# Transformer layer: windowed attention, gated convolution and top-two experts, prompt plus decode

A Trainium2 kernel in raw Bass, and a series of changes to it. Each change is traced through the code, then its result is given.

The kernel pipelines 17 token tiles (16 prompt tiles and one of 8 decode rows) through projection, banded attention with sinks, a 31-tap convolution branch, output projection and routing. Each engine has its own stream, and named semaphores order the streams; many of them count one per tile. The normalised rows go to `h_dram`, and the routed pairs are sorted into at most 63 blocks of 128 rows, each belonging to one expert. A ring of three weight and input buffers feeds those blocks: GpSimd gathers rows, TensorE multiplies, ScalarE and VectorE scale the result, and ScalarE stores it to `y_dram`. A last phase gathers two `y_dram` rows per token, adds them to the residual and normalises.

## The inputs

The reference program's inputs, by name, type and shape:

~~~text
x_prompt: float32 [1, 2048, 1024]
x_sample: float32 [8, 1, 1024]
cache_k: float32 [1, 8, 128, 2, 64]
cache_v: float32 [1, 8, 128, 2, 64]
state_conv: float32 [1, 8, 30, 512]
w_in: float32 [1, 1024, 1792]
b_in: float32 [1, 1792]
sinks: float32 [1, 8]
conv_w: float32 [1, 31, 512]
conv_b: float32 [1, 512]
ln_conv_g: float32 [1, 512]
ln_conv_b: float32 [1, 512]
w_out: float32 [1, 1024, 1024]
b_out: float32 [1, 1024]
ln1_g: float32 [1, 1024]
ln1_b: float32 [1, 1024]
w_router_group: float32 [1, 1024, 4]
w_router_expert: float32 [1, 1024, 4, 8]
w1: float32 [1, 32, 1024, 256]
w3: float32 [1, 32, 1024, 256]
w2: float32 [1, 32, 256, 1024]
ln2_g: float32 [1, 1024]
ln2_b: float32 [1, 1024]
~~~

## The kernel

This version passes the check below. Parts that the changes do not touch are left out, as marked.

~~~python
from contextlib import ExitStack
import numpy as np
import concourse.bass as bass
from concourse import mybir
F32 = mybir.dt.float32
I32 = mybir.dt.int32
U32 = mybir.dt.uint32
ALU = mybir.AluOpType
ACT = mybir.ActivationFunctionType
AX = mybir.AxisListType.X
P = 128
D = 1024
SEQ = 2048
DEC = 8
HEADS, KVH, HD = 8, 2, 64
G = HEADS // KVH
HALF = HD // 2
AD = HEADS * HD
KVD = KVH * HD
WIN = 128
CH = D - AD
TAPS = 31
IN = AD + 2 * KVD + 2 * CH
NG, EPG = 4, 8
NE = NG * EPG
FF = 256
EPS = 1e-5
ALPHA = 2.0 ** 0.25
SCALE = HD ** -0.5
NEG = -1e30
PAST = 16384
KD = D // P
CC = CH // P
NT = SEQ // P
TOK = SEQ + DEC
PAIRS = 2 * TOK
NB = (PAIRS + NE * (P - 1)) // P
RING = 3
assert NB % RING == 0
MAXC = -(-TOK // P)
NBT = 64
assert NB <= NBT
_c = {}
_n = 0
# ... lines 45 to 48 left out
NCONST = _n
def constants():
    c = np.zeros((P, NCONST), np.float32)
    def put(name, value):
        a, b = _c[name]
        c[:, a:b] = value
    i = np.arange(P)
    put("ident", np.eye(P, dtype=np.float32))
    put("before", (i[:, None] < i[None, :]).astype(np.float32))
    put("ones", 1.0)
    prev = np.where(i[None, :] > i[:, None], 0.0, NEG)
    cur = np.where(i[None, :] <= i[:, None], 0.0, NEG)
    put("band", np.concatenate([prev, cur], 1))
    put("band0", np.concatenate([np.full((P, P), NEG), cur], 1))
    put("iota", i[None, :])
    inv = np.float32(10000.0) ** (-np.arange(HALF, dtype=np.float32) / np.float32(HALF))
    pos = np.concatenate([np.arange(SEQ), np.full(P, PAST)]).astype(np.float32)
    ang = (pos[:, None] * inv.astype(np.float32)).astype(np.float32)
    table = np.concatenate([np.cos(ang), np.sin(ang)], 1).astype(np.float32)
    put("rope", table.reshape(NT + 1, P, 2 * HALF).transpose(1, 0, 2).reshape(P, -1))
    put("tok", np.arange(NT + 1)[None, :] * P + i[:, None])
    put("thresh", P * np.arange(MAXC)[None, :])
    put("mhalf", -0.5)
    return c
def after(eng, sem, tile, last=None, per=1):
    if isinstance(tile, int):
        if last is not None:
            tile = min(tile, last)
        if tile < 0:
            return
    eng.wait_ge(sem, (tile + 1) * per)
SEMS = """zlin_ok fill_out out1_ev const_in w_in_in w_out_in x_in xres_in convw_in pe_xT pe_inq pe_inkv pe_inca pe_incg pe_qT pe_kT pe_uT pe_scA
pe_scB pe_ptA pe_ptB pe_pvA pe_pvB pe_yN pe_zT pe_atT pe_out0 pe_out1 pe_hT pe_router pe_rank pe_cwT xT_ev
qT_ev kT_ev uT_ev hT_ev atT_ev ptA_ev ptB_ev z_ev inq_ev inkv_ev inca_ev incg_ev rope_q rope_k glu_sig u_ok
v_ok scA_ev nmA_ok expA_ok scB_ev nmB_ok expB_ok pv_ev es_ok l_ok tail_ok conv_ok cstat_ok cnm_ok zsig_ok
mixc_ok xres_ok out0_ev r_ok lstat_ok lnm_ok lz_ok lg_ok h_ok h_out ro_ev ro_nm ro_e1 ro_d ro_e2 onehot_ok
rk_ev cw_ok init_ok g_init k_out v_out u_out s_state s_k s_ks s_vs s_sinks s_u29 s_k127 s_v127 s_kc pe_sA
sA_ev pe_sB sB_ev pe_sC pe_sD sD_ev sm_ok s_exp s_p pe_sF s_fin tab_build pe_tab tab_ok eids_ok idx_ok0
idx_ok1 idx_ok2 xg_in0 xg_in1 xg_in2 w_ld0 w_ld1 w_ld2 y_out0 y_out1 y_out2 pe_xg pe_up pe_gT pe_dn xgT_ev
a_sig g_ok gT_ev y_ev0 y_ev1 ln2_in i_c0 i_c1 c_g0 c_g1 c_h0 c_h1 c_o0 c_o1 c_r c_st c_nm c_z c_m c_y
""".split()
def layer(nc, a, o, scratch):
    with ExitStack() as ctx:
        s = {n: ctx.enter_context(nc.semaphore(n)) for n in SEMS}
        def sb(name, cols, dt=F32, rows=P):
            return ctx.enter_context(nc.sbuf_tensor(name, [rows, cols], dt))
        def view(buf, **dims):
            names = list(dims)
            return buf.rearrange(f"p ({' '.join(names)}) -> p {' '.join(names)}", **dims)
        w_in_mem = sb("w_in_mem", KD * IN)
        w_out_mem = sb("w_out_mem", KD * D)
        const = sb("const", NCONST)
        C = {n: const[:, x:y] for n, (x, y) in _c.items()}
        ln_g = sb("ln_g", D)
        ln_b = sb("ln_b", D)
        b_in = sb("b_in", IN)
# ... lines 105 to 116 left out
        def take(cols):
            at = used[0]
            used[0] += cols
            assert used[0] <= work_cols, used[0]
            return work[:, at:at + cols]
# ... lines 122 to 142 left out
        smA = view(take(G * 2 * P), h=G, s=2 * P)
        smB = view(take(G * 2 * P), h=G, s=2 * P)
        ptA = view(take(G * 2 * P), h=G, w=2, t=P)
        ptB = view(take(G * 2 * P), h=G, w=2, t=P)
        attn = take(AD)
        mixT = view(take(KD * P), k=KD, t=P)
        xres = take(D)
        r = take(D)
        hT = view(take(D), k=KD, t=P)
        cw = view(take(CC * (TAPS + 3)), c=CC, j=TAPS + 3)
        sm = take(160)
        mx, nm, rs, es, dd, li = (sm[:, 8 * i:8 * i + 8] for i in range(6))
        cst6, cmv, crs, cnm, cve = sm[:, 48:54], sm[:, 54:56], sm[:, 56:57], sm[:, 57:58], sm[:, 58:59]
        lst, lmv, lrs, lnm, lve = sm[:, 60:72], sm[:, 72:74], sm[:, 74:75], sm[:, 75:76], sm[:, 76:77]
        lg8, g8, v8 = sm[:, 80:88], sm[:, 88:96], sm[:, 96:104]
        gidx, ngm, gsum, rd, re2, rr, pen = (sm[:, 104:105], sm[:, 105:106], sm[:, 106:107], sm[:, 107:108],
                                             sm[:, 108:109], sm[:, 109:110], sm[:, 112:116])
        eg4 = sm[:, 116:120]
        e2s, g2s, r2s = sm[:, 120:122], sm[:, 122:124], sm[:, 124:126]
        le = take(NE)
        oh1, oh2, ohs, rk = take(NE), take(NE), take(NE), take(NE)
        ttr_out = take(NE)
        tail = view(take(CC * (TAPS - 1)), c=CC, t=TAPS - 1)
        gi_u = sb("gi_u", 8, U32)
        zeros = sb("zeros", 256)
        ei_u = sb("ei_u", 8, U32)
        bank_T = ctx.enter_context(nc.psum_tensor("bank_T", [P, 1024], F32))
        bank_S = ctx.enter_context(nc.psum_tensor("bank_S", [P, 1024], F32))
        P0 = ctx.enter_context(nc.psum_tensor("P0", [P, 512], F32))
        P1 = ctx.enter_context(nc.psum_tensor("P1", [P, 512], F32))
        M0 = ctx.enter_context(nc.psum_tensor("M0", [P, 512], F32))
        M1 = ctx.enter_context(nc.psum_tensor("M1", [P, 512], F32))
        T8 = view(bank_T[:, :], k=KD, t=P)
        W = [w_in_mem[:, 0:6144], w_in_mem[:, 6144:12288], w_out_mem[:, 0:6144]]
        used[0] = 0
        xg = [take(D) for _ in range(RING)]
        xgT = view(take(D), k=KD, t=P)
        sg = take(FF)
        gs = take(FF)
        gu = take(FF)
        gT = view(take(FF), k=2, t=P)
        ye = take(RING * D)
        ge = [take(D), take(D)]
        table_g = take(NBT)
        tables_end = used[0]
        cum, startb, nblk = take(NE), take(NE), take(NE)
        cmpb = take(NE * MAXC)
        bexp = take(NBT * NE)
        bex = take(NBT)
# ... lines 192 to 208 left out
        chh = [take(D), take(D)]
        h_dram, y_dram = scratch
        ident = C["ident"]
        block = ctx.enter_context(nc.Block())
        ITER = (list(range(-1, 3)), (3, NT - 2), list(range(NT - 2, NT + 3)))
        def rows_of(tile):
            return DEC if isinstance(tile, int) and tile == NT else P
        def has(tile, last=NT):
            return not isinstance(tile, int) or 0 <= tile <= last
        def pipeline(eng, body, sample):
            for t in ITER[0]:
                body(t)
            with eng.Fori(*ITER[1]) as t:
                body(t)
            for t in ITER[2]:
                if t == NT:
                    sample()
                body(t)
        cwn = r[0:TAPS + 3, 0:CH]
        Ks = view(smA.rearrange("p h s -> p (h s)"), b=DEC, n=KVD)
        Vs = view(smB.rearrange("p h s -> p (h s)"), b=DEC, n=KVD)
        KsT = view(ptA.rearrange("p h w t -> p (h w t)"), b=DEC, s=WIN)
        state_n = view(ptB.rearrange("p h w t -> p (h w t)"), i=2, n=CH)
        ext = view(sb("ext", CC * DEC * TAPS)[:, :], c=CC, b=DEC, j=TAPS)
        prod = view(x[:, 0:CC * DEC * TAPS], c=CC, b=DEC, j=TAPS)
        smp = sb("smp", 480)
        qTs = view(smp[:, 0:32], g=G, b=DEC)
        sT = smp[:, 32:96]
        PTs = smp[:, 96:160]
        Ps = smp[0:64, 160:288]
        mix_s = view(smp[:, 288:320], g=G, b=DEC)
        conv_s = view(smp[:, 320:352], c=CC, b=DEC)
        s_mx, s_nm, s_rs, s_es, s_dd, s_li, s_ns = (smp[0:64, 352 + i:353 + i] for i in range(7))
        NROW = DEC * (TAPS - 1) // 2
        @block.sync
        def _(sp):
            sp.dma_start(const[:, :], a["consts"]).then_inc(s["const_in"], 16)
            sp.dma_start(x, a["x_prompt"][0:P, :]).then_inc(s["x_in"], 16)
            sp.dma_start(w_in, a["w_in"].rearrange("(p k) n -> p k n", k=KD)).then_inc(s["w_in_in"], 16)
            for kv in range(KVH):
                src = a["w_out"][0:AD, :].rearrange("(kv g d) n -> kv d g n", kv=KVH, g=G)[kv]
                sp.dma_start(w_out[kv * HD:(kv + 1) * HD, 0:G, :], src).then_inc(s["w_out_in"], 16)
            sp.dma_start(w_out[:, G:KD, :],
                         a["w_out"][AD:D, :].rearrange("(c p) n -> p c n", p=P)).then_inc(s["w_out_in"], 16)
            sp.wait_ge(s["g_init"], 1)
            first_free = PAIRS // P + 1
            unused = y_dram[first_free * P:, :].rearrange("(b p) (q n) -> b p q n", p=P, n=256)
            for b in range(NB - first_free):
                sp.dma_start(unused[b], zeros[:, :].unsqueeze(1).broadcast_to([P, D // 256, 256])).then_inc(s["fill_out"], 16)
            def step(t):
                if isinstance(t, int) and t == NT - 1:
                    after(sp, s["rope_k"], NT - 1)
                    sp.dma_start(o["new_k_prompt"], k_r).then_inc(s["k_out"], 16)
                    after(sp, s["inkv_ev"], NT - 1)
                    sp.dma_start(o["new_v_prompt"], v_next).then_inc(s["v_out"], 16)
                    after(sp, s["u_ok"], NT - 1)
                    sp.dma_start(o["new_conv_prompt"], u[P - TAPS + 1:P, :]).then_inc(s["u_out"], 16)
                if has(t + 2) and not (isinstance(t, int) and t + 2 < 1):
                    n = rows_of(t + 2)
                    after(sp, s["pe_xT"], t + 1)
                    src = a["x_sample"] if n == DEC else a["x_prompt"][bass.ds((t + 2) * P, P), :]
                    sp.dma_start(x[0:n, :], src).then_inc(s["x_in"], 16)
                if has(t - 1):
                    n = rows_of(t - 1)
                    after(sp, s["r_ok"], t - 2)
                    src = a["x_sample"] if n == DEC else a["x_prompt"][bass.ds((t - 1) * P, P), :]
                    sp.dma_start(xres[0:n, :], src).then_inc(s["xres_in"], 16)
                if has(t - 2):
                    n = rows_of(t - 2)
                    after(sp, s["h_ok"], t - 2)
                    dst = h_dram[SEQ:TOK, :] if n == DEC else h_dram[bass.ds((t - 2) * P, P), :]
                    sp.dma_start(dst, r[0:n, :]).then_inc(s["h_out"], 16)
            def sample():
# ... lines 282 to 306 left out
            sp.dma_start(ln_b[:, :], a["ln2_b"].partition_broadcast(P)).then_inc(s["ln2_in"], 16)
            after(sp, s["pe_incg"], NT)
            after(sp, s["pe_out1"], NT)
            sp.wait_ge(s["eids_ok"], 1)
            n_blocks = sp.value_load(bex_i[0:1, NBT:NBT + 1], min_val=PAIRS // P + 1, max_val=NB)
            def load(b, j, i):
                e = sp.value_load(bex_i[0:1, bass.ds(b, 1)], min_val=0, max_val=NE - 1)
                for m, name in enumerate(("w1", "w3")):
                    src = a[name][bass.ds(e, 1)].rearrange("e (p k) f -> (e p) (k f)", k=KD)
                    sp.dma_start(W[j][:, m * KD * FF:(m + 1) * KD * FF], src).then_inc(s[f"w_ld{j}"], 16)
                src = a["w2"][bass.ds(e, 1)].rearrange("e (p k) n -> (e p) (k n)", k=2)
                sp.dma_start(W[j][:, 2 * KD * FF:], src).then_inc(s[f"w_ld{j}"], 16)
            for b in range(RING):
                load(b, b, 0)
            with sp.Fori(1, NB // RING) as i:
                for j in range(RING):
                    with sp.If(i * RING + j < n_blocks):
                        after(sp, s["pe_dn"], i * RING + j - RING)
                        load(i * RING + j, j, i)
            def fetch(t, p, n, before):
                if before is not None:
                    sp.wait_ge(s["c_r"], before)
                src = h_dram[SEQ:TOK, :] if n == DEC else h_dram[bass.ds(t * P, P), :]
                sp.dma_start(chh[p][0:n, :], src).then_inc(s[f"c_h{p}"], 16)
            def store(t, p, n):
                sp.wait_ge(s["c_y"], t + 1)
                dst = o["y_sample"] if n == DEC else o["y_prompt"][bass.ds(t * P, P), :]
                sp.dma_start(dst, cy[p][1][0:n, :]).then_inc(s[f"c_o{p}"], 16)
# ... lines 335 to 354 left out
        def _(pe):
            mm, tr = nc.tensor.matmul, nc.tensor.transpose
            def pass_a(dst, c0, n, rows):
                for k in range(KD):
                    last = mm(dst[0:rows, 0:n], xT[:, k, 0:rows], w_in[:, k, c0:c0 + n],
                              start=(k == 0), stop=(k == KD - 1))
                return last
            def scores(kv, sem):
                for g in range(G):
                    last = mm(bank_S[:, g * 2 * P:(g + 1) * 2 * P], qT[kv * HD:(kv + 1) * HD, g, :],
                              kT2[kv * HD:(kv + 1) * HD, :], start=True, stop=True)
                last.then_inc(sem, 1)
            def flip(pt, sm_h, sem):
                for g in range(G):
                    for w in range(2):
                        last = tr(T8[:, 2 * g + w, :], sm_h[:, g, w * P:(w + 1) * P], ident)
                last.then_inc(sem, 1)
            def values(kv, pt, sem):
                for g in range(G):
                    for w in range(2):
                        last = mm(M0[:, (kv * G + g) * HD:(kv * G + g + 1) * HD], pt[:, g, w, :],
                                  V2[:, w, kv * HD:(kv + 1) * HD], start=(w == 0), stop=(w == 1))
                last.then_inc(sem, 1)
            def project(half, dst, rows, tile):
                lhs = (lambda k: mix_s[:, k, :]) if rows == DEC else (lambda k: mixT[:, k, :])
                for k in range(KD):
                    l = lhs(k) if k < G else mixT[:, k, 0:rows]
                    last = mm(dst[0:rows, :], l, w_out[:, k, half * 512:(half + 1) * 512],
                              start=(k == 0), stop=(k == KD - 1))
                return last
            pe.wait_ge(s["const_in"], 16)
            pe.wait_ge(s["convw_in"], 64)
            for c in range(CC):
                last = tr(M1[:, c * (TAPS + 3):(c + 1) * (TAPS + 3)], cwn[:, c * P:(c + 1) * P],
                          ident[0:TAPS + 3, 0:TAPS + 3])
            last.then_inc(s["pe_cwT"], 1)
            def step(t):
# ... lines 392 to 394 left out
                if A:
                    pe.wait_ge(s["x_in"], (t + 2) * 16)
                    after(pe, s["ptB_ev"], t - 1)
                    for k in range(KD):
                        last = tr(T8[:, k, 0:na], x[0:na, k::KD], ident[0:na, 0:na])
                    last.then_inc(s["pe_xT"], 1)
                if Cc:
                    after(pe, s["atT_ev"], t - 1, NT - 1)
# ... lines 403 to 411 left out
                if B:
# ... lines 413 to 418 left out
                    for g in range(G):
                        last = tr(M0[:, g * P:(g + 1) * P], q_r[:, g * P:(g + 1) * P], ident)
                    last.then_inc(s["pe_qT"], 1)
                    tr(bank_S[:, 0:P], k_r, ident).then_inc(s["pe_kT"], 1)
                    for c in range(CC):
                        last = tr(bank_S[:, 512 + c * P:512 + (c + 1) * P], u[:, c * P:(c + 1) * P], ident)
                    last.then_inc(s["pe_uT"], 1)
                if Dd:
                    after(pe, s["xT_ev"], t + 1, NT)
# ... lines 428 to 433 left out
                if A:
                    if first:
                        pe.wait_ge(s["w_in_in"], 16)
                    after(pe, s["xT_ev"], t + 1)
                    after(pe, s["inca_ev"], t)
                    after(pe, s["out0_ev"], t - 2)
                    pass_a(P0, 0, AD, na).then_inc(s["pe_inq"], 1)
                if Dd:
                    after(pe, s["hT_ev"], t - 2)
# ... lines 443 to 455 left out
                if A:
                    after(pe, s["incg_ev"], t)
                    after(pe, s["out1_ev"], t - 2)
                    pass_a(P1, AD, 2 * KVD, na).then_inc(s["pe_inkv"], 1)
                if B:
                    after(pe, s["expA_ok"], t)
# ... lines 462 to 466 left out
                if A:
                    after(pe, s["inq_ev"], t + 1)
                    pass_a(P0, AD + 2 * KVD, CH, na).then_inc(s["pe_inca"], 1)
                if B:
                    after(pe, s["ptA_ev"], t)
# ... lines 472 to 481 left out
                if A:
                    after(pe, s["inkv_ev"], t + 1)
                    pass_a(P1, AD + 2 * KVD + CH, CH, na).then_inc(s["pe_incg"], 1)
                if B:
                    after(pe, s["ptB_ev"], t)
                    values(1, ptB, s["pe_pvB"])
                if Cc:
                    if isinstance(t, int) and t == 1:
                        pe.wait_ge(s["w_out_in"], 48)
                    after(pe, s["mixc_ok"], t - 1)
                    after(pe, s["atT_ev"], t - 1, NT - 1)
# ... lines 493 to 514 left out
            def sample():
# ... lines 516 to 542 left out
                last.then_inc(s["pe_sB"], 1)
                pe.wait_ge(s["sB_ev"], 1)
                tr(M0[0:64, 128:256], sT, ident).then_inc(s["pe_sC"], 1)
                pe.wait_ge(s["s_p"], 1)
                tr(M1[:, 128:192], Ps, ident[0:64, 0:64]).then_inc(s["pe_sD"], 1)
                pe.wait_ge(s["sD_ev"], 1)
                pe.wait_ge(s["s_vs"], 32)
# ... lines 550 to 565 left out
            def turn(b, j, i):
                pe.wait_ge(s[f"xg_in{j}"], 16 * (i + 1))
                after(pe, s["xgT_ev"], b - 1)
                for k in range(KD):
                    last = tr(T8[:, k, :], xg[j][:, k::KD], ident)
                last.then_inc(s["pe_xg"], 1)
            def up(b, j, i):
                wv = W[j][:, 0:2 * KD * FF].rearrange("p (m k f) -> p k m f", m=2, k=KD)
                after(pe, s["xgT_ev"], b)
                pe.wait_ge(s[f"w_ld{j}"], 48 * (i + 1))
                after(pe, s["g_ok"], b - 1)
                for k in range(KD):
                    last = mm(P0[:, :].rearrange("p (m f) -> p m f", m=2), xgT[:, k, :], wv[:, k],
                              start=(k == 0), stop=(k == KD - 1))
                last.then_inc(s["pe_up"], 1)
            def turn_g(b):
                after(pe, s["g_ok"], b)
                after(pe, s["gT_ev"], b - 1)
                for k in range(2):
                    last = tr(M0[:, k * P:(k + 1) * P], gu[:, k::2], ident)
                last.then_inc(s["pe_gT"], 1)
            def down(b, j):
                after(pe, s["gT_ev"], b)
                after(pe, s["y_ev0"], b - 1)
                after(pe, s["y_ev1"], b - 1)
                for half in range(2):
                    for k in range(2):
                        at = 2 * KD * FF + k * D + half * 512
                        last = mm(bank_S[:, half * 512:(half + 1) * 512], gT[:, k, :], W[j][:, at:at + 512],
                                  start=(k == 0), stop=(k == 1))
                last.then_inc(s["pe_dn"], 1)
# ... lines 597 to 620 left out
        def _(act):
# ... lines 622 to 624 left out
            act.dma_start(wr_v[:, :, NG:], a["w_router_expert"].rearrange("(p k) n -> p k n", k=KD)).then_inc(s["init_ok"], 16)
            act.dma_start(cwn[0:TAPS, :], a["conv_w"]).then_inc(s["convw_in"], 16)
            for i, n in enumerate(("conv_b", "ln_conv_g", "ln_conv_b")):
                act.dma_start(cwn[TAPS + i:TAPS + i + 1, :], a[n]).then_inc(s["convw_in"], 16)
            act.dma_start(nsink[:, :], a["sinks"].partition_broadcast(P)).then_inc(s["s_sinks"], 16)
            for b in range(DEC):
# ... lines 631 to 634 left out
            def exps(smx, c0, sem_in, sem_out, t):
                after(act, sem_in, t)
                for g in range(G):
                    last = fn(smx[:, g, :], smx[:, g, :], ACT.Exp, bias=nm[:, c0 + g:c0 + g + 1], scale=SCALE,
                              accum_out=rs[:, c0 + g:c0 + g + 1])
                last.then_inc(sem_out, 1)
            def step(t):
                A, B, Cc, Dd = has(t + 1), has(t, NT - 1), has(t - 1), has(t - 2)
                na, nc_, nd = rows_of(t + 1), rows_of(t - 1), rows_of(t - 2)
                if A:
                    after(act, s["pe_xT"], t + 1)
                    after(act, s["pe_incg"], t)
                    fn(xT[:, :, 0:na], T8[:, :, 0:na], ACT.Copy).then_inc(s["xT_ev"], 1)
                if B:
                    after(act, s["pe_qT"], t)
                    after(act, s["pe_scB"], t - 1)
                    fn(qT.rearrange("p g t -> p (g t)"), M0[:, :], ACT.Copy).then_inc(s["qT_ev"], 1)
                    if isinstance(t, int) and t == 0:
                        act.wait_ge(s["g_init"], 1)
                    fn(kT2[:, 0:P], kT2[:, P:2 * P], ACT.Copy)
                    act.drain()
                    after(act, s["pe_kT"], t)
                    fn(kT2[:, P:2 * P], bank_S[:, 0:P], ACT.Copy).then_inc(s["kT_ev"], 1)
                    after(act, s["pe_uT"], t)
                    after(act, s["tail_ok"], t - 1)
                    fn(uT[:, :, TAPS - 1:], bank_S[:, 512:1024].rearrange("p (c t) -> p c t", c=CC),
                       ACT.Copy).then_inc(s["uT_ev"], 1)
                if Dd:
                    after(act, s["pe_hT"], t - 2)
                    after(act, s["pe_router"], t - 3)
                    fn(hT[:, :, 0:nd], T8[:, :, 0:nd], ACT.Copy).then_inc(s["hT_ev"], 1)
                    after(act, s["ro_nm"], t - 2)
                    fn(eg4[0:nd, :], lg8[0:nd, 0:NG], ACT.Exp, bias=ngm[0:nd, :], scale=1.0,
# ... lines 668 to 672 left out
                if Cc:
                    after(act, s["cnm_ok"], t - 1)
                    after(act, s["pe_zT"], t - 2)
                    fn(z[0:nc_, :], M1[0:nc_, :], ACT.Identity, bias=cnm[0:nc_, :], scale=crs[0:nc_, :]).then_inc(s["z_ev"], 1)
                if B:
                    after(act, s["pe_ptA"], t)
                    after(act, s["pe_pvA"], t - 1)
                    fn(ptA.rearrange("p h w t -> p (h w t)"), bank_T[:, :], ACT.Copy).then_inc(s["ptA_ev"], 1)
                    exps(smB, G, s["nmB_ok"], s["expB_ok"], t)
                    after(act, s["l_ok"], t)
# ... lines 683 to 685 left out
                    after(act, s["pe_pvB"], t - 1)
                    fn(ptB.rearrange("p h w t -> p (h w t)"), bank_T[:, :], ACT.Copy).then_inc(s["ptB_ev"], 1)
                if Cc:
                    after(act, s["zlin_ok"], t - 1)
                    after(act, s["mixc_ok"], t - 2)
                    fn(zsig[:, :, 0:nc_], zlin[:, :, 0:nc_], ACT.Sigmoid).then_inc(s["zsig_ok"], 1)
                if A:
                    after(act, s["incg_ev"], t + 1)
                    fn(cg[0:na, :], cg[0:na, :], ACT.Sigmoid).then_inc(s["glu_sig"], 1)
                if B:
                    after(act, s["pe_atT"], t)
                    after(act, s["pe_out1"], t - 1)
                    fn(mixT[:, 0:G, :].rearrange("p g t -> p (g t)"), M1[:, :], ACT.Copy).then_inc(s["atT_ev"], 1)
                if Cc:
                    after(act, s["lnm_ok"], t - 1)
                    fn(r[0:nc_, :], r[0:nc_, :], ACT.Identity, bias=lnm[0:nc_, :], scale=lrs[0:nc_, :]).then_inc(s["lz_ok"], 1)
            def sample():
                act.wait_ge(s["pe_sA"], 1)
                fn(KsT.rearrange("p b s -> p (b s)"), bank_T[:, :], ACT.Copy)
                fn(qTs.rearrange("p g b -> p (g b)"), M0[:, 0:32], ACT.Copy)
                for c in range(CC):
                    at = (c // 2) * 512 + (c % 2) * 2 * NROW
                    fn(ext[:, c, :, 0:TAPS - 1], bank_S[:, at:at + 2 * NROW].rearrange("p (b j) -> p b j", b=DEC), ACT.Copy)
                    last = fn(ext[:, c, :, TAPS - 1], M0[:, 64 + c * DEC:64 + (c + 1) * DEC], ACT.Copy)
                last.then_inc(s["sA_ev"], 1)
                act.wait_ge(s["pe_sB"], 1)
                sT4 = view(sT, b=DEC, kv=KVH, g=G)
                for kv, bank in enumerate((M1, bank_S)):
                    last = fn(sT4[:, :, kv, :], view(bank[:, 0:DEC * G], b=DEC, g=G), ACT.Copy)
                last.then_inc(s["sB_ev"], 1)
                act.wait_ge(s["sm_ok"], 1)
                fn(Ps, M0[0:64, 128:256], ACT.Exp, bias=s_nm, scale=SCALE, accum_out=s_rs)
                fn(s_es, s_dd, ACT.Exp).then_inc(s["s_exp"], 1)
                act.wait_ge(s["pe_sD"], 1)
                fn(PTs, M1[:, 128:192], ACT.Copy).then_inc(s["sD_ev"], 1)
                act.wait_ge(s["pe_sF"], 1)
                o_v = M0[:, 256:256 + 64].rearrange("p (b kv g) -> p kv g b", b=DEC, kv=KVH)
                fn(mix_s[0:HD], o_v[0:HD, 0], ACT.Copy)
                fn(mix_s[HD:P], o_v[HD:P, 1], ACT.Copy).then_inc(s["s_fin"], 1)
            pipeline(act, step, sample)
            act.wait_ge(s["tab_ok"], 1)
            act.wait_ge(s["fill_out"], 16 * (NB - PAIRS // P - 1))
            n_blocks = act.value_load(bex_i[0:1, NBT:NBT + 1], min_val=PAIRS // P + 1, max_val=NB)
            def turned(b):
                after(act, s["pe_xg"], b)
                after(act, s["pe_up"], b - 1)
                fn(xgT.rearrange("p k t -> p (k t)"), bank_T[:, :], ACT.Copy).then_inc(s["xgT_ev"], 1)
            def gated(b):
                after(act, s["pe_up"], b)
                after(act, s["g_ok"], b - 1)
                fn(sg, P0[:, 0:FF], ACT.Sigmoid).then_inc(s["a_sig"], 1)
            def result(b, j, i):
                after(act, s["pe_dn"], b)
                after(act, s[f"y_out{j}"], i - 1, per=16)
                dst = ye[:, j * D:j * D + 512]
                fn(dst, bank_S[:, 0:512], ACT.Copy, scale=table_g[:, bass.ds(b, 1)]).then_inc(s["y_ev0"], 1)
                after(act, s["y_ev0"], b)
                after(act, s["y_ev1"], b)
                act.dma_start(y_dram[bass.ds(b * P, P), :], ye[:, j * D:(j + 1) * D]).then_inc(s[f"y_out{j}"], 16)
            turned(0)
            for b in range(RING):
                gated(b)
                turned(b + 1)
                if b:
                    result(b - 1, b - 1, 0)
            with act.Fori(1, NB // RING) as i:
                for j in range(RING):
                    b = i * RING + j
# ... lines 754 to 757 left out
                    with act.If(b - 1 < n_blocks):
                        result(b - 1, (j - 1) % RING, i if j else i - 1)
            with act.If(NB - 1 < n_blocks):
                result(NB - 1, RING - 1, NB // RING - 1)
            def normal(t, p, n):
                act.wait_ge(s["c_nm"], t + 1)
                zz = cy[p][1][0:n, :]
                fn(zz, zz, ACT.Identity, bias=c_nmr[0:n, :], scale=c_rstd[0:n, :]).then_inc(s["c_z"], 1)
# ... lines 766 to 770 left out
        def _(v):
            tt, ts, stt = nc.vector.tensor_tensor, nc.vector.tensor_scalar, nc.vector.scalar_tensor_tensor
            cp, ttr = nc.vector.tensor_copy, nc.vector.tensor_tensor_reduce
            v.wait_ge(s["const_in"], 16)
            v.memset(lg8, NEG)
            v.memset(counts[:, :], 0.0)
# ... lines 777 to 779 left out
            v.wait_ge(s["pe_cwT"], 1)
            cp(cw.rearrange("p c j -> p (c j)"), M1[:, 0:CC * (TAPS + 3)]).then_inc(s["cw_ok"], 1)
            v.wait_ge(s["s_sinks"], 16 * (1 + DEC))
            ts(nsink[:, :], nsink[:, :], -1.0, None, ALU.mult)
            ts(s_ns, s_ns, -1.0, None, ALU.mult)
            v.wait_ge(s["init_ok"], 16 * 6)
            v.drain()
            def softmax_max(kv, smx, sem_pe, sem_ev, sem_nm, t, flipped):
                v.wait_ge(s["const_in"], 16)
                after(v, sem_pe, t)
                after(v, flipped, t - 1)
                mask = C["band0"] if isinstance(t, int) and t == 0 else C["band"]
                c0 = kv * G
                for g in range(G):
                    last = ttr(smx[:, g, :], bank_S[:, g * 2 * P:(g + 1) * 2 * P], mask, 1.0, 3 * NEG, ALU.add, ALU.max,
                               mx[:, c0 + g:c0 + g + 1])
                last.then_inc(sem_ev, 1)
                v.drain()
                stt(nm[:, c0:c0 + G], mx[:, c0:c0 + G], -SCALE, nsink[:, c0:c0 + G], ALU.mult, ALU.min).then_inc(sem_nm, 1)
            def taps(t, j0, j1):
                for j in range(j0, j1):
                    for c in range(CC):
                        if j == 0:
                            last = ts(conv[:, c, :], uT[:, c, 0:P], cw[:, c, 0:1], cw[:, c, TAPS:TAPS + 1], ALU.mult, ALU.add)
                        else:
                            last = stt(conv[:, c, :], uT[:, c, j:j + P], cw[:, c, j:j + 1], conv[:, c, :], ALU.mult, ALU.add)
                    if j < TAPS - 1:
                        v.drain()
                return last
            def step(t):
# ... lines 810 to 908 left out
                if Cc:
                    after(v, s["pe_zT"], t - 1)
                    for c in range(CC):
                        last = ts(zlin[:, c, 0:nc_], M1[:, c * P:c * P + nc_], cw[:, c, TAPS + 1:TAPS + 2],
                                  cw[:, c, TAPS + 2:TAPS + 3], ALU.mult, ALU.add)
                    last.then_inc(s["zlin_ok"], 1)
                    after(v, s["zsig_ok"], t - 1)
                    after(v, s["pe_out1"], t - 2)
# ... lines 917 to 967 left out
                if Cc:
                    after(v, s["pe_out1"], t - 1)
                    tt(r[0:nc_, 512:], P1[0:nc_, :], xres[0:nc_, 512:], ALU.add).then_inc(s["out1_ev"], 1)
                    v.drain()
                    for i in range(2):
# ... lines 973 to 1057 left out
            v.drain()
            n_blocks = v.value_load(bex_i[0:1, NBT:NBT + 1], min_val=PAIRS // P + 1, max_val=NB)
            def swiglu(b):
                after(v, s["a_sig"], b)
                tt(gs, P0[:, 0:FF], sg, ALU.mult)
                v.drain()
                after(v, s["pe_gT"], b - 1)
                tt(gu, P0[:, FF:2 * FF], gs, ALU.mult).then_inc(s["g_ok"], 1)
            def turned(b):
                after(v, s["pe_gT"], b)
                after(v, s["pe_dn"], b - 1)
                cp(gT.rearrange("p k t -> p (k t)"), M0[:, 0:FF]).then_inc(s["gT_ev"], 1)
            def result(b, j, i):
                after(v, s["pe_dn"], b)
                after(v, s[f"y_out{j}"], i - 1, per=16)
                ts(ye[:, j * D + 512:(j + 1) * D], bank_S[:, 512:], table_g[:, bass.ds(b, 1)], None,
                   ALU.mult).then_inc(s["y_ev1"], 1)
            for b in range(RING):
# ... lines 1076 to 1078 left out
                swiglu(b)
            with v.Fori(1, NB // RING) as i:
                for j in range(RING):
                    b = i * RING + j
# ... lines 1083 to 1085 left out
                    with v.If(b < n_blocks):
                        swiglu(b)
            with v.If(NB - 1 < n_blocks):
                turned(NB - 1)
                result(NB - 1, RING - 1, NB // RING - 1)
            v.wait_ge(s["ln2_in"], 32)
            def combine(t, p, n, visit):
                v.wait_ge(s[f"c_g{p}"], 32 * (visit + 1))
                v.wait_ge(s[f"c_h{p}"], 16 * (visit + 1))
                y0, y1, hh = cy[p][0][0:n, :], cy[p][1][0:n, :], chh[p][0:n, :]
                tt(y0, y0, y1, ALU.add)
                v.drain()
                stt(y1, hh, ALPHA, y0, ALU.mult, ALU.add).then_inc(s["c_r"], 1)
                v.drain()
                for i in range(2):
                    nc.vector.bn_stats(c_st[0:n, 6 * i:6 * i + 6], y1[:, 512 * i:512 * (i + 1)])
                v.drain()
                nc.vector.bn_aggr(c_mv[0:n, :], c_st[0:n, :]).then_inc(s["c_st"], 1)
                v.wait_ge(s["c_z"], t + 1)
                tt(y1, y1, ln_g[0:n, :], ALU.mult)
                v.drain()
                tt(y1, y1, ln_b[0:n, :], ALU.add).then_inc(s["c_y"], 1)
            with v.Fori(0, NT // 2) as i:
                for p in range(2):
                    combine(2 * i + p, p, P, i)
            combine(NT, 0, DEC, NT // 2)
        @block.gpsimd
        def _(g):
            gtt, gts, gcp = nc.gpsimd.tensor_tensor, nc.gpsimd.tensor_scalar, nc.gpsimd.tensor_copy
            g.memset(tick[:, :], 0.0)
            g.memset(V2[:, 1, :], 0.0)
            g.memset(zeros[:, :], 0.0)
            g.memset(uT[:, :, 0:TAPS - 1], 0.0)
            g.memset(kT2[:, P:2 * P], 0.0).then_inc(s["g_init"], 1)
            g.drain()
            col = [0]
            def hold_ge(sem, value):
                g.wait_ge(sem, value)
                if not isinstance(value, int):
                    if col[0] == 0:
                        gtt(tick[:, 1:2], tick[:, 0:1], tick[:, 0:1], ALU.add)
                        g.drain()
                    else:
                        col[0] += 1
                        gtt(tick[:, col[0]:col[0] + 1], tick[:, 0:1], tick[:, 0:1], ALU.add)
            def hold(sem, tile, last=None):
                if isinstance(tile, int):
                    after(g, sem, tile, last)
                else:
                    hold_ge(sem, tile + 1)
            def rstd(mv, ve, rstd_, nmr, n, sem):
                gts(ve[0:n, :], mv[0:n, 1:2], EPS, None, ALU.add)
                g.drain()
                gtt(rstd_[0:n, :], ve[0:n, :], C["mhalf"][0:n, :], ALU.pow)
                g.drain()
                gtt(ve[0:n, :], mv[0:n, 0:1], rstd_[0:n, :], ALU.mult)
                g.drain()
                gts(nmr[0:n, :], ve[0:n, :], -1.0, None, ALU.mult).then_inc(sem, 1)
            def step(t):
                B, Cc = has(t, NT - 1), has(t - 1)
                nc_ = rows_of(t - 1)
                if Cc:
                    hold(s["cstat_ok"], t - 1)
                    hold(s["z_ev"], t - 2)
                    rstd(cmv, cve, crs, cnm, nc_, s["cnm_ok"])
                if B:
                    hold(s["pe_pvB"], t - 1)
                    gcp(V2[:, 0, :], V2[:, 1, :])
                    g.drain()
                    hold(s["inkv_ev"], t)
                    gcp(V2[:, 1, :], v_next).then_inc(s["v_ok"], 1)
                if Cc:
                    hold_ge(s["xres_in"], t * 16)
                    gts(xres[0:nc_, :], xres[0:nc_, :], ALPHA, None, ALU.mult)
                    g.drain()
                    gtt(xres[0:nc_, :], xres[0:nc_, :], b_out[0:nc_, :], ALU.add).then_inc(s["xres_ok"], 1)
                    hold(s["lstat_ok"], t - 1)
                    rstd(lmv, lve, lrs, lnm, nc_, s["lnm_ok"])
                    hold(s["lg_ok"], t - 1)
                    gtt(r[0:nc_, :], r[0:nc_, :], ln_b[0:nc_, :], ALU.add).then_inc(s["h_ok"], 1)
# ... lines 1166 to 1168 left out
            hold_ge(s["h_out"], 16 * (NT + 1))
            n_blocks = g.value_load(bex_i[0:1, NBT:NBT + 1], min_val=PAIRS // P + 1, max_val=NB)
            def gather(b, j, i):
                hold(s["pe_xg"], b - RING)
                gcp(gidx3[:, j:j + 1], table_i[:, bass.ds(b, 1)]).then_inc(s[f"idx_ok{j}"], 1)
                hold_ge(s[f"idx_ok{j}"], i + 1)
                g.indirect_dma_start(xg[j], None, h_dram,
                                     bass.IndirectOffsetOnAxis(ap=gidx3[:, j:j + 1], axis=0)).then_inc(s[f"xg_in{j}"], 16)
            for b in range(RING):
                gather(b, b, 0)
            with g.Fori(1, NB // RING) as i:
                for j in range(RING):
                    with g.If(i * RING + j < n_blocks):
                        gather(i * RING + j, j, i)
            for j in range(RING):
                stores = g.value_load(stores_i[0:1, j:j + 1], min_val=PAIRS // P // RING, max_val=NB // RING)
                hold_ge(s[f"y_out{j}"], stores * 16)
            def pick(t, p, visit, freed):
                if freed:
                    hold_ge(s[f"c_o{p}"], visit * 16)
                gcp(cidx[:, 2 * p:2 * p + 2], slot_i[:, bass.ds(2 * t, 2)]).then_inc(s[f"i_c{p}"], 1)
                hold_ge(s[f"i_c{p}"], visit + 1)
                for k in range(2):
                    g.indirect_dma_start(cy[p][k], None, y_dram,
                                         bass.IndirectOffsetOnAxis(ap=cidx[:, 2 * p + k:2 * p + k + 1], axis=0)
                                         ).then_inc(s[f"c_g{p}"], 16)
            def stats(t, n):
                hold_ge(s["c_st"], t + 1)
                gts(c_ve[0:n, :], c_mv[0:n, 1:2], EPS, None, ALU.add).then_inc(s["c_m"], 1)
                hold_ge(s["c_m"], 3 * t + 1)
                gtt(c_rstd[0:n, :], c_ve[0:n, :], C["mhalf"][0:n, :], ALU.pow).then_inc(s["c_m"], 1)
                hold_ge(s["c_m"], 3 * t + 2)
                gtt(c_ve[0:n, :], c_mv[0:n, 0:1], c_rstd[0:n, :], ALU.mult).then_inc(s["c_m"], 1)
                hold_ge(s["c_m"], 3 * t + 3)
                gts(c_nmr[0:n, :], c_ve[0:n, :], -1.0, None, ALU.mult).then_inc(s["c_nm"], 1)
# ... lines 1204 to 1213 left out
INS = {
# ... lines 1215 to 1220 left out
OUTS = {
# ... lines 1222 to 1228 left out
def kernel(**inputs):
# ... lines 1230 to 1236 left out
    for name, value in arrays.items():
        a[name[3:]] = nc.dram_tensor(name, value.shape, F32, kind="ExternalInput").ap()
    o = {name: nc.dram_tensor(f"out_{name}", flat, F32, kind="ExternalOutput").ap()
         for name, (flat, _) in OUTS.items()}
    h_dram = nc.dram_tensor("h_rows", (TOK, D), F32, kind="Internal").ap()
    y_dram = nc.dram_tensor("expert_rows", (NB * P, D), F32, kind="Internal").ap()
# ... lines 1243 to 1246 left out
~~~

## The check

Each version is built for the chip and then run in the instruction-level simulator with its race detector on. The run must end, and the outputs must be finite and agree with the reference within bounds. A version can fail by a data race (a PSUM bank conflict among them), a semaphore race, a deadlock, NaN or inf, wrong values, a read of memory that it has not written, or a refusal by the build. The simulator fills memory that was never written with NaN and refuses most reads of bytes that still belong to an earlier tile.

## Change 1, to the kernel above

This one passes the check and is taken as given; a later change starts from it.

~~~diff
--- before.py
+++ after.py
@@ -77,7 +77,7 @@
         if tile < 0:
             return
     eng.wait_ge(sem, (tile + 1) * per)
-SEMS = """zlin_ok fill_out out1_ev const_in w_in_in w_out_in x_in xres_in convw_in pe_xT pe_inq pe_inkv pe_inca pe_incg pe_qT pe_kT pe_uT pe_scA
+SEMS = """zlin_ok out1_ev const_in w_in_in w_out_in x_in xres_in convw_in pe_xT pe_inq pe_inkv pe_inca pe_incg pe_qT pe_kT pe_uT pe_scA
 pe_scB pe_ptA pe_ptB pe_pvA pe_pvB pe_yN pe_zT pe_atT pe_out0 pe_out1 pe_hT pe_router pe_rank pe_cwT xT_ev
 qT_ev kT_ev uT_ev hT_ev atT_ev ptA_ev ptB_ev z_ev inq_ev inkv_ev inca_ev incg_ev rope_q rope_k glu_sig u_ok
 v_ok scA_ev nmA_ok expA_ok scB_ev nmB_ok expB_ok pv_ev es_ok l_ok tail_ok conv_ok cstat_ok cnm_ok zsig_ok
@@ -250,11 +250,6 @@
                 sp.dma_start(w_out[kv * HD:(kv + 1) * HD, 0:G, :], src).then_inc(s["w_out_in"], 16)
             sp.dma_start(w_out[:, G:KD, :],
                          a["w_out"][AD:D, :].rearrange("(c p) n -> p c n", p=P)).then_inc(s["w_out_in"], 16)
-            sp.wait_ge(s["g_init"], 1)
-            first_free = PAIRS // P + 1
-            unused = y_dram[first_free * P:, :].rearrange("(b p) (q n) -> b p q n", p=P, n=256)
-            for b in range(NB - first_free):
-                sp.dma_start(unused[b], zeros[:, :].unsqueeze(1).broadcast_to([P, D // 256, 256])).then_inc(s["fill_out"], 16)
             def step(t):
                 if isinstance(t, int) and t == NT - 1:
                     after(sp, s["rope_k"], NT - 1)
@@ -724,7 +719,6 @@
                 fn(mix_s[HD:P], o_v[HD:P, 1], ACT.Copy).then_inc(s["s_fin"], 1)
             pipeline(act, step, sample)
             act.wait_ge(s["tab_ok"], 1)
-            act.wait_ge(s["fill_out"], 16 * (NB - PAIRS // P - 1))
             n_blocks = act.value_load(bex_i[0:1, NBT:NBT + 1], min_val=PAIRS // P + 1, max_val=NB)
             def turned(b):
                 after(act, s["pe_xg"], b)
@@ -1114,7 +1108,6 @@
             gtt, gts, gcp = nc.gpsimd.tensor_tensor, nc.gpsimd.tensor_scalar, nc.gpsimd.tensor_copy
             g.memset(tick[:, :], 0.0)
             g.memset(V2[:, 1, :], 0.0)
-            g.memset(zeros[:, :], 0.0)
             g.memset(uT[:, :, 0:TAPS - 1], 0.0)
             g.memset(kT2[:, P:2 * P], 0.0).then_inc(s["g_init"], 1)
             g.drain()
~~~

## Change 2, on top of change 1

~~~diff
--- before.py
+++ after.py
@@ -77,7 +77,7 @@
         if tile < 0:
             return
     eng.wait_ge(sem, (tile + 1) * per)
-SEMS = """zlin_ok out1_ev const_in w_in_in w_out_in x_in xres_in convw_in pe_xT pe_inq pe_inkv pe_inca pe_incg pe_qT pe_kT pe_uT pe_scA
+SEMS = """zlin_ok fill_out out1_ev const_in w_in_in w_out_in x_in xres_in convw_in pe_xT pe_inq pe_inkv pe_inca pe_incg pe_qT pe_kT pe_uT pe_scA
 pe_scB pe_ptA pe_ptB pe_pvA pe_pvB pe_yN pe_zT pe_atT pe_out0 pe_out1 pe_hT pe_router pe_rank pe_cwT xT_ev
 qT_ev kT_ev uT_ev hT_ev atT_ev ptA_ev ptB_ev z_ev inq_ev inkv_ev inca_ev incg_ev rope_q rope_k glu_sig u_ok
 v_ok scA_ev nmA_ok expA_ok scB_ev nmB_ok expB_ok pv_ev es_ok l_ok tail_ok conv_ok cstat_ok cnm_ok zsig_ok
@@ -719,6 +719,7 @@
                 fn(mix_s[HD:P], o_v[HD:P, 1], ACT.Copy).then_inc(s["s_fin"], 1)
             pipeline(act, step, sample)
             act.wait_ge(s["tab_ok"], 1)
+            act.wait_ge(s["fill_out"], 16 * (NB - PAIRS // P - 1))
             n_blocks = act.value_load(bex_i[0:1, NBT:NBT + 1], min_val=PAIRS // P + 1, max_val=NB)
             def turned(b):
                 after(act, s["pe_xg"], b)
@@ -1108,6 +1109,7 @@
             gtt, gts, gcp = nc.gpsimd.tensor_tensor, nc.gpsimd.tensor_scalar, nc.gpsimd.tensor_copy
             g.memset(tick[:, :], 0.0)
             g.memset(V2[:, 1, :], 0.0)
+            g.memset(zeros[:, :], 0.0)
             g.memset(uT[:, :, 0:TAPS - 1], 0.0)
             g.memset(kT2[:, P:2 * P], 0.0).then_inc(s["g_init"], 1)
             g.drain()
~~~

The change declares fill_out again, has the scalar stream wait for it to reach 16 * (NB - PAIRS // P - 1) before the expert blocks, and restores the memset of zeros. Two things are to be checked: whether the memset of zeros leaves g_init counting what its waiters expect, and whether instructions in this version raise fill_out to the awaited value.

`g.memset(zeros[:, :], 0.0)` carries no `then_inc`. The increment of `g_init` sits on the `kT2` memset, which still follows the other four, and `act.wait_ge(s["g_init"], 1)` asks for 1. The first place holds.

The new wait asks for `16 * (NB - PAIRS // P - 1)`, which is 16 × (63 - 32 - 1) = 480. The version it starts from has no `fill_out` in `SEMS`, so a line there naming `s["fill_out"]` would meet a missing key. That version passes, so it holds no increment, and for `fill_out` the diff adds a name and a wait only. The semaphore stays at 0.

ScalarE parks in front of `turned(0)`, and `xgT_ev` stays 0. On TensorE `up(0)` and `turn(1)` both need `xgT_ev` at 1, so `pe_dn` stays 0 and `pe_xg` cannot pass 1. VectorE's `swiglu(0)` waits for `a_sig` from `gated(0)`, GpSimd's `gather(4)` for `pe_xg` at 2, and the sync stream's load of block 3 for `pe_dn` at 1. All of them wait on ScalarE: a deadlock.

Verdict: it deadlocks.

Result: the version deadlocked.

~~~text
DeadlockException: Deadlock detected!
simulate(): machine quiescent with 7 timeline(s) still parked — deadlock:
  The program has branches, so an instruction said to be still to come may never run.
  Core 0: ACT is stuck at I-2402 (TensorLoad, kernel.py:723): fill_out (Sem101) is 0 and must be >= 480. Nothing found on this core adds to it.
  Core 0: DVE is stuck at I-4676 (TensorTensor, kernel.py:1057): a_sig (Sem229) is 0 and must be >= 1. ACT I-2413 (Activation, kernel.py:731) would add 1, but comes 5 instructions after I-2402, where ACT is stuck; 5 more instructions would add to it.
  Core 0: PL is stuck at I-5162 (TensorTensor, kernel.py:1125): pe_xg (Sem224) is 1 and must be >= 2. PE I-1751 (Matmult, kernel.py:565) would add 1, but comes 17 instructions after I-1733, where PE is stuck; 5 more instructions would add to it.
[cut]
~~~

## Change 3, to the kernel above

~~~diff
--- before.py
+++ after.py
@@ -724,7 +724,6 @@
                 fn(mix_s[HD:P], o_v[HD:P, 1], ACT.Copy).then_inc(s["s_fin"], 1)
             pipeline(act, step, sample)
             act.wait_ge(s["tab_ok"], 1)
-            act.wait_ge(s["fill_out"], 16 * (NB - PAIRS // P - 1))
             n_blocks = act.value_load(bex_i[0:1, NBT:NBT + 1], min_val=PAIRS // P + 1, max_val=NB)
             def turned(b):
                 after(act, s["pe_xg"], b)
~~~

The change removes the scalar stream's wait on fill_out, while the sync stream still issues the zero fills of y_dram and still increments that semaphore. Two things are to be checked: whether each zero fill is ordered before the result store to the same y_dram rows, and whether each zero fill is ordered before the gathers in pick that read y_dram.

`unused` begins at row `first_free * P`, 33 × 128 = 4224, and takes 30 fills. The sync stream issues them before `step`, so its load of prompt tile 1 into `x` stands behind them on the same queue. That load has 128 rows and runs on all 16 DMA engines. The Trainium skill's page "DMA: Bandwidth & Descriptors" states that an engine's semaphore increment lands only after every earlier write of that engine. One load of `x` is in flight at a time, because `after(sp, s["pe_xT"], t + 1)` gates the next. So `x_in` at 32 means that the fills have landed.

TensorE waits for 32 in `pe.wait_ge(s["x_in"], (t + 2) * 16)` at `t` = 0, ahead of `down`, which raises `pe_dn`. `result` on ScalarE waits for `pe_dn` before its store. Every fill precedes every store.

`pick` stands below the loop of `hold_ge(s[f"y_out{j}"], stores * 16)`, with `stores` at least 32 // 3 = 10. Each `y_out` increment comes from a store, which lies behind the fills, so the gathers do too.

Verdict: it passes the check.

Result: the version passed the check.

## Change 4, to the kernel above

~~~diff
--- before.py
+++ after.py
@@ -1114,7 +1114,6 @@
             gtt, gts, gcp = nc.gpsimd.tensor_tensor, nc.gpsimd.tensor_scalar, nc.gpsimd.tensor_copy
             g.memset(tick[:, :], 0.0)
             g.memset(V2[:, 1, :], 0.0)
-            g.memset(zeros[:, :], 0.0)
             g.memset(uT[:, :, 0:TAPS - 1], 0.0)
             g.memset(kT2[:, P:2 * P], 0.0).then_inc(s["g_init"], 1)
             g.drain()
~~~

The change removes the GpSimd memset of zeros and keeps the sync stream's transfers from zeros into y_dram. Two things are to be checked: whether g_init still reaches 1 after the memsets its waiters rely on, and whether zeros is written by some instruction before the sync stream's fill transfers read it.

`g_init` is raised by `g.memset(kT2[:, P:2 * P], 0.0).then_inc(s["g_init"], 1)`, which stays behind the memsets of `tick`, `V2[:, 1, :]` and `uT[:, :, 0:TAPS - 1]`. `sp.wait_ge(s["g_init"], 1)` and the scalar stream's wait at `t == 0` both ask for 1. The signal still arrives.

The sync stream then issues 63 - 33 = 30 transfers with the source `zeros[:, :].unsqueeze(1).broadcast_to([P, D // 256, 256])`, which reads all 256 columns on all 128 partitions. Before them it has started loads into `const`, `x`, `w_in` and `w_out` and has waited for `g_init` alone. What `g_init` vouches for is the GpSimd stream up to the `kT2` memset. That stretch is printed whole, and its four memsets write `tick`, `V2`, `uT` and `kT2`. `zeros` is an allocation of its own, `sb("zeros", 256)`, so a write to another tensor does not fill it.

The first fill, `b` = 0, therefore reads bytes that no instruction ordered before it has written. The simulator refuses that read.

Verdict: it reads memory that it has not written, or goes out of bounds.

Result: the version read memory that it had not written, or went out of bounds.

~~~text
RuntimeError: Attempt to read data for sbuf tensor zeros (id: 22) accessed memory that's uninitialized
~~~
